# A change to a kernel

A Trainium2 kernel in raw Bass. Each change is traced through the code before it is run; then its result is given, and at the end why.

## The inputs

From the reference program:

~~~python
D_MODEL = 1024
BATCH = 1
SEQ = 512
DEPTH = 1
DEC_BATCH = 8
DEC_SEQ = 8
PAST_LEN = 2048
PAGE_SIZE = 128
D_MIX = D_MODEL
A_HEADS = 4
A_DK = 128
A_DV = 128
A_WIDTH = A_HEADS * A_DV
B_HEADS = 8
B_DH = 64
B_WIDTH = B_HEADS * B_DH
IDX_HEADS = 16
IDX_DIM = 64
TOPK_MAX = 256
ROPE_THETA = 500000.0
B_ROT = B_DH // 4
IDX_ROT = IDX_DIM // 4
HGRN_CHUNK = 64
Q_BLOCK = 128
LN_EPS = 1e-5
ALPHA = (2.0 * DEPTH) ** 0.25
BETA = (8.0 * DEPTH) ** -0.25
IN_WIDTHS = (A_HEADS * A_DK, A_HEADS * A_DK, A_WIDTH, A_WIDTH,
             B_WIDTH, B_WIDTH, B_WIDTH, B_WIDTH,
             IDX_HEADS * IDX_DIM, IDX_DIM, IDX_HEADS)
IN_OFFSETS = tuple(sum(IN_WIDTHS[: i + 1]) for i in range(len(IN_WIDTHS) - 1))
D_IN = sum(IN_WIDTHS)
kernel_name = "hymba_hgrn2_dsa_deepnorm_step"
_drawn_inputs = setup_inputs
def setup_inputs(seed: int = 0) -> dict:
    key = jax.random.key(seed)
    ks = jax.random.split(key, 16)
    n_pages = PAST_LEN // PAGE_SIZE
    n_used = DEC_BATCH * n_pages
    n_pool = (n_used * 5) // 4
    f32 = jnp.float32
    nrm = lambda k, shape, s: s * jax.random.normal(k, shape, f32)
    page_table = jax.random.permutation(ks[0], n_pool)[:n_used].reshape(DEC_BATCH, n_pages).astype(jnp.int32)
    return {
        "x_prompt": nrm(ks[1], (BATCH, SEQ, D_MODEL), 1.0),
        "x_sample": nrm(ks[2], (DEC_BATCH, DEC_SEQ, D_MODEL), 1.0),
        "cache_k": nrm(ks[3], (n_pool, DEPTH, PAGE_SIZE, B_HEADS, B_DH), 1.0),
        "cache_v": nrm(ks[4], (n_pool, DEPTH, PAGE_SIZE, B_HEADS, B_DH), 1.0),
        "cache_kidx": nrm(ks[5], (n_pool, DEPTH, PAGE_SIZE, IDX_DIM), 1.0),
        "state_hgrn": nrm(ks[6], (DEPTH, DEC_BATCH, A_HEADS, A_DK, A_DV), 0.5),
        "page_table": page_table,
        "w_in": nrm(ks[7], (DEPTH, D_MODEL, D_IN), D_MODEL ** -0.5),
        "hgrn_lb_logits": nrm(ks[8], (DEPTH + 1, A_HEADS * A_DK), 0.5),
        "hgrn_norm_g": 1.0 + nrm(ks[9], (DEPTH, A_DV), 0.02),
        "idx_norm_g": 1.0 + nrm(ks[10], (DEPTH, IDX_DIM), 0.02),
        "idx_norm_b": nrm(ks[11], (DEPTH, IDX_DIM), 0.02),
        "w_out": nrm(ks[12], (DEPTH, D_MIX, D_MODEL), BETA * D_MIX ** -0.5),
        "ln_g": 1.0 + nrm(ks[13], (DEPTH, D_MODEL), 0.02),
        "ln_b": nrm(ks[14], (DEPTH, D_MODEL), 0.02),
    }
def setup_inputs(seed=0):
    import zlib
    import numpy as np
    out = dict(_drawn_inputs(seed))
    spreads = {}
    factors = {'cache_k': 3.409,
     'cache_v': 2.709,
     'cache_kidx': 2.885,
     'hgrn_norm_g': 23.886,
     'idx_norm_b': 2.765,
     'ln_g': 7.447,
     'ln_b': 7.844}
    for name, (base, spread) in spreads.items():
        noise = np.random.default_rng([zlib.crc32(name.encode()), seed]).standard_normal(out[name].shape)
        drawn = base * np.exp(spread * noise) if base else spread * noise
        out[name] = __import__('jax').numpy.asarray(drawn.astype(out[name].dtype))
    for name, factor in factors.items():
        out[name] = (out[name] * factor).astype(out[name].dtype)
    return out
~~~

## The kernel

This version passes the check below. Parts that the changes do not touch are left out, as marked.

~~~python
from contextlib import ExitStack
import numpy as np
import concourse.bass as bass
from concourse import mybir
ALU = mybir.AluOpType
ACT = mybir.ActivationFunctionType
F32 = mybir.dt.float32
BF16 = mybir.dt.bfloat16
I32 = mybir.dt.int32
U8 = mybir.dt.uint8
AX = mybir.AxisListType
P = 128
D = 1024
SEQ = 512
NSEQ, NNEW = 8, 8
NS = NSEQ * NNEW
TOK = SEQ + NS
NT = SEQ // P
KC = D // P
HA = 4
HB, DH = 8, 64
HI = 16
PAGE, NPG = 128, 16
PAST = PAGE * NPG
W2 = HB * DH
LS = PAST + NS
# ... lines 27 to 31 left out
ROT = 8
# ... lines 33 to 35 left out
CH = 64
# ... lines 37 to 39 left out
def shape_constants():
    c = {}
    c["ident"] = np.eye(P, dtype=np.float32)
    half = ROT
# ... lines 44 to 60 left out
    pick = np.zeros((NS, NSEQ, 4, 32), np.float32)
    for s in range(NSEQ):
        for qq in range(NNEW):
            for hh in range(2):
                pick[s * NNEW + qq, s, :, hh * NNEW + qq] = 1
    c["pick"] = pick.reshape(NS, NSEQ * P)
    c["sameq"] = (np.arange(P)[:, None] % NNEW == np.arange(NS)[None, :] % NNEW).astype(np.float32)
    lv = np.zeros((P, len(LEVELS), CH), np.float32)
    s, t = np.arange(P)[:, None] % CH, np.arange(CH)[None, :]
# ... lines 70 to 76 stand in the diff
    c["ofseq"] = (np.arange(NS)[:, None] // NNEW == np.arange(NSEQ)[None, :]).astype(np.float32)
    return c
class Tally:
    def __init__(self, eng, sem, n=0):
        self.eng, self.sem, self.n = eng, sem, n
    def add(self, ins):
        ins.then_inc(self.sem, 1)
        self.n = self.n + 1
    def wait(self):
        self.eng.wait_ge(self.sem, self.n)
    def link(self, ins):
        self.add(ins)
        self.wait()
def hybrid_step(nc, x_prompt, x_sample, cache_k, cache_v, cache_kidx, state_hgrn, page_table,
# ... lines 91 to 94 left out
    w_rows = w_in[0].rearrange("(c p) n -> p c n", p=P)
# ... lines 96 to 98 left out
    with ExitStack() as ctx:
        def sb(name, shape, dt=F32):
            return ctx.enter_context(nc.sbuf_tensor(name, shape, dt))
        def sem(name):
            return ctx.enter_context(nc.semaphore(name))
        def sems(name, n):
            return [sem(f"{name}{i}") for i in range(n)]
        ident = sb("ident", [P, P])
        rope = sb("rope", [P, NT + 1, 2 * ROT])
        tri = sb("tri", [P, 3, P])
        own = sb("own", [NS, 3, NS])
        pick = sb("pick", [NS, NSEQ * P], BF16)
        sameq = sb("sameq", [P, NS])
# ... lines 112 to 118 stand in the diff
        late = sb("late", [P, 2 * 4 * TOK + (NT + 1) * W2 + PW])
        kT = late[:, 0:4 * TOK].rearrange("p (c n) -> p c n", c=4)
        qT = late[:, 4 * TOK:8 * TOK].rearrange("p (c n) -> p c n", c=4)
        gB = late[:, 8 * TOK:8 * TOK + (NT + 1) * W2].rearrange("p (t n) -> p t n", n=W2)
# ... lines 123 to 125 left out
        bias_s = sb("bias_s", [NS, LS], BF16)
        small = sb("small", [P, 192])
        gn = sb("gn", [P, P])
        wbuf = sb("wbuf", [P, 2, KC, 512])
        ARENA = 25600
        arena = sb("arena", [P, ARENA])
        at = [0]
        def carve(n):
            a = at[0]
            at[0] += n
            assert at[0] <= ARENA, at[0]
            return arena[:, a:a + n]
        psum = ctx.enter_context(nc.psum_tensor("banks", [P, 8, 512], F32))
# ... lines 139 to 141 left out
        q_tok = qi_tok[:, :, W2:D]
# ... lines 143 to 162 left out
        SCORES = at[0]
# ... lines 164 to 180 left out
        w_got = sems("w_got", 2)
# ... lines 182 to 184 left out
        roped = sem("roped")
# ... lines 186 to 190 left out
        bias_ok, sp_ok = sem("bias_ok"), sem("sp_ok")
# ... lines 192 to 197 left out
        prel, prelu, pacc, weighed = sem("prel"), sem("prelu"), sem("pacc"), sem("weighed")
# ... lines 199 to 201 left out
        halves_out = [0]
        ROWS = [P] * NT + [NS]
# ... lines 204 to 210 stand in the diff
        PB = 3
        RB = 3
# ... lines 213 to 220 left out
        SLOT = {x: n for n, x in enumerate(ORDER)}
        FIRST_TILE = {g: [x for x in ORDER if x[0] == g][0] for g in range(1, GB_)}
        LAST_TILE = {g: [x for x in ORDER if x[0] == g][-1] for g in range(1, GB_)}
        ROPED_QI = 1 + 1 + NT - QT0
        ROPED_Q = {t: ROPED_QI + NT + 1 + (SLOT[5, t] - SLOT[5, NT]) + 1 for t in range(NT + 1)}
# ... lines 226 to 230 left out
        aF = carve(8 * TOK).rearrange("p (c n) -> p c n", c=8)
        aT = carve((NT + 1) * D).rearrange("p (t n) -> p t n", n=D)
        osb = carve(NSEQ * P).rearrange("p (s n) -> p s n", n=P)
# ... lines 234 to 267 stand in the diff
        NG = 4 * NSEQ
        FEATURES = [4, 5, 6, 7, 0, 1, 2, 3]
        BY_TOKEN = {g: [(g, t, h) for t in range(NT) for h in range(2)] + [(g, NT, 0)] for g in (GB_, IA_)}
        UNITS = (BY_TOKEN[GB_][2:] + [("f", i, h) for i in FEATURES[:4] for h in range(2)] + BY_TOKEN[IA_]
                 + [("f", i, h) for i in FEATURES[4:] for h in range(2)])
        assert len(UNITS) == NG
        FILLS = ([(GB_, t) for t in range(NT + 1)] + [("f", i, h) for i in FEATURES[:4] for h in range(2)]
                 + [(IA_, t) for t in range(NT + 1)] + [("f", i, h) for i in FEATURES[4:] for h in range(2)]
                 + [(GA_, t) for t in range(NT + 1)])
# ... lines 277 to 287 stand in the diff
        at[0] = KEEP2
        xr = [carve(D) for _ in range(2)]
        assert at[0] <= LOADED
# ... lines 291 to 388 left out
        def load_w(e, g):
            c0, w = GROUPS[g]
            e.dma_start(wbuf[:, WB[g], :, 0:w], w_rows[:, :, c0:c0 + w]).then_inc(w_got[WB[g]], 16)
        with nc.Block() as block:
            @block.sync
            def _(sp):
# ... lines 395 to 398 left out
                sp.dma_start(gki[:, 0, :], idx_norm_g.partition_broadcast(P)).then_inc(ki_par_in, 16)
                sp.dma_start(gki[:, 1, :], idx_norm_b.partition_broadcast(P)).then_inc(ki_par_in, 16)
                sp.dma_start(rope[:], c_rope).then_inc(ki_par_in, 16)
                for dst, src in ((sameq, c_sameq), (own, c_own), (pick_f, c_pick), (tri, c_tri)):
                    sp.dma_start(dst[:], src).then_inc(const_in, 16)
                for a in range(2):
                    for h in range(HA):
                        sp.dma_start(lbl[:, a, h:h + 1], hgrn_lb_logits[a, h * P:(h + 1) * P].unsqueeze(1)).then_inc(lb_in, 16)
# ... lines 407 to 416 stand in the diff
                sp.dma_start(seqcols, c_seqcols).then_inc(par_in, 16)
                sp.wait_ge(o_ok, NSEQ)
                def load_x(t):
                    sp.dma_start(xr[t % 2][0:ROWS[t]], xp_rows[t] if t < NT else xs_rows).then_inc(xr_in[t % 2], 16)
                load_x(0)
                load_x(1)
                sp.wait_ge(fill, len(FILLS))
                for c in range(2):
                    sp.dma_start(wo[c], wo_rows[:, 4 * c:4 * c + 4]).then_inc(wo_in, 16)
                sp.wait_ge(ke_ok, len(UPDATES))
# ... lines 427 to 472 left out
            def _(pe):
# ... lines 474 to 539 left out
                def combine(s):
                    pe.wait_ge(relu_ok, 4 * s + 4)
                    for k in range(4):
                        mm = pe.matmul(psum[32 * k:32 * k + 32, CB + s // 4, :], w_seq[:, s, :],
                                       relu_s[s % 2][:, k * 512:(k + 1) * 512], start=(s % 4 == 0), stop=(s % 4 == 3),
                                       skip_group_check=True)
# ... lines 546 to 556 left out
                for s in range(NSEQ):
                    mm = pe.matmul(psum[:, TB, s * NNEW:(s + 1) * NNEW], qis[0:DH, s].rearrange("p h q -> p (h q)"),
                                   kiT[0:DH, SEQ + s * NNEW:SEQ + (s + 1) * NNEW], start=True, stop=True,
                                   skip_group_check=True)
# ... lines 561 to 564 left out
                def turn_queries(g, t):
# ... lines 566 to 568 left out
                    for job in query_jobs(t):
                        if job >= 2:
                            pe.wait_ge(qi_tr_ev, job - 1)
                        for c in range(4):
                            c0 = (4 * (job % 2) + c) * P
# ... lines 574 to 584 left out
                def turn(x, bank):
                    n = TURN_NO[x]
                    src, t = (k_tok, q_tok)[x[0] == "q"], x[1]
# ... lines 588 to 600 left out
                        turn(x, RB)
                pe.wait_ge(relu_ok, 4 * NSEQ)
# ... lines 603 to 631 stand in the diff
                    if s:
                        pe.wait_ge(o_ok, s)
# ... lines 634 to 648 stand in the diff
                    pe.wait_ge(p_ev, q_no(n) + 1)
                    pe.wait_ge(v_in[n % 2], 64 * (n // 2) + 64)
                    if g == 0 and s:
                        pe.wait_ge(o_ok, s)
# ... lines 653 to 664 stand in the diff
                    for j in range(4):
                        mm = pe.matmul(psum[32 * j:32 * j + 16, MB, M_O], pT_n[:, 32 * j:32 * j + 16],
                                       v_tok[:, NT, j * P:(j + 1) * P], start=True, stop=True, skip_group_check=True)
                    mm.then_inc(pv, 1)
                def feature_half(i, half, chunks):
                    n, m = FILL_NO["f", i, half], FEATURES.index(i)
                    if chunks[0] == 0:
                        pe.wait_ge(wf_in[m % 2], 16 * (m // 2) + 16)
# ... lines 673 to 678 left out
                def token_tile(g, t, chunks, bank=FB, free=None):
                    n = FILL_NO[g, t]
                    if chunks[0] == 0:
                        pe.wait_ge(w_got[WB[g]], 16 * WCOUNT[g])
                        pe.wait_ge(fill_ev, n if free is None else free)
                    split = 2 if t == NT else 1
                    for c in chunks:
                        for a in range(split):
                            mm = pe.matmul(psum[a * NS:a * NS + ROWS[t], bank, 0:512 // split],
                                           xT[:, c, t * P:t * P + ROWS[t]],
                                           wbuf[:, WB[g], c, a * 512 // split:(a + 1) * 512 // split],
                                           start=(c == 0), stop=(c == KC - 1), skip_group_check=(split == 2))
                    if chunks[-1] == KC - 1:
                        mm.then_inc(fill, 1)
                def unit(n, part):
                    kind, i, h = UNITS[n]
                    if kind == "f":
                        feature_half(i, h, range(4 * part, 4 * part + 4))
                    elif i == NT:
                        token_tile(kind, i, range(4 * part, 4 * part + 4))
                    else:
                        token_tile(kind, i, range(4 * h + 2 * part, 4 * h + 2 * part + 2))
                everything = range(KC)
                pe.wait_ge(proj_ev, max(n for n in range(len(ORDER)) if n % PB == FB) + 1)
                token_tile(GB_, 0, everything)
                pe.wait_ge(prelu, 3 * HI)
                for t in range(NT):
                    turn(("q", t), SB0 + 1 + t)
                pe.wait_ge(proj_ev, len(ORDER))
                pe.wait_ge(bias_ok, 1)
# ... lines 709 to 733 stand in the diff
                            pe.wait_ge(tr2_act, 8)
# ... lines 735 to 742 stand in the diff
                    if n >= 2:
                        pe.wait_ge(lv_ev, n - 1)
                    if n == 0:
                        pe.wait_ge(fill_ev, FILL_NO[GA_, 1] + 1)
# ... lines 747 to 754 left out
                    for h in range(HA):
                        for a in range(2 if c < NT else 1):
                            c0 = c * P + a * CH
                            mm = pe.matmul(psum[a * CH:(a + 1) * CH, 1 + n % 2, h * CH:(h + 1) * CH], kk[:, h, c0:c0 + CH],
                                           qq[:, h, c0:c0 + CH], start=True, stop=True, skip_group_check=True)
                    mm.then_inc(lv, 1)
                def prompt_logits(a):
# ... lines 762 to 768 stand in the diff
                    r = DH * (h % 2)
                    pe.matmul(psum[:, 3 + a % 2, 0:(b + 1) * P], qT[r:r + DH, h // 2, b * P:(b + 1) * P],
                              kT[r:r + DH, h // 2, 0:(b + 1) * P], start=True, stop=True).then_inc(lg, 1)
# ... lines 772 to 788 left out
                def turn_back(n, piece, r, width):
                    if n >= 2:
                        pe.wait_ge(turned_ev, n - 1)
                    for c in range(4):
                        src = piece(c)
# ... lines 794 to 984 left out
            def _(act):
# ... lines 986 to 1060 left out
                def load_wf(n):
                    act.dma_start(w_f[n % 2], w_rows[:, :, FEATURES[n] * P:(FEATURES[n] + 1) * P]).then_inc(wf_in[n % 2], 16)
# ... lines 1063 to 1068 left out
                def filled(x, bank=FB):
                    n = FILL_NO[x]
                    act.wait_ge(fill, n + 1)
                    if x[0] == "f":
                        _, i, h = x
# ... lines 1074 to 1077 left out
                    if t < NT:
                        nc.scalar.copy(dest[:, t, :], psum[:, bank, :]).then_inc(fill_ev, 1)
                        return
                    for a in range(2):
                        ins = nc.scalar.copy(dest[0:NS, t, a * 256:(a + 1) * 256], psum[a * NS:a * NS + NS, bank, 0:256])
                        if a == 0:
                            ins.then_inc(act_own, 1)
                    halves_out[0] += 1
                    act.wait_ge(act_own, halves_out[0])
                    ins.then_inc(fill_ev, 1)
# ... lines 1088 to 1105 stand in the diff
                        act.wait_ge(p_tr, 5 * s)
                    else:
                        act.wait_ge(banks_ok, 4)
                    nc.scalar.activation(probs_n[:, 0:NS], psum[:, MB, M_S], ACT.Exp, bias=nmx[s % 2][:, 4:5],
                                         accum_out=sums[s % 2][:, 4:5]).then_inc(ex, 1)
                    act.wait_ge(nm_ok, s + 1)
                    nc.scalar.activation(cexp[s % 2], nmx[s % 2], ACT.Exp, bias=nmax[s % 2], scale=-1.0).then_inc(c_ok, 1)
# ... lines 1113 to 1137 stand in the diff
                filled((GA_, 0), 0)
                nc.scalar.activation(qa, qa, ACT.Silu).then_inc(q_ok, 1)
                nc.scalar.activation(gB[:, 0:NT], gB[:, 0:NT], ACT.Silu).then_inc(gb_ok, 1)
# ... lines 1141 to 1151 left out
                def probs_out(a):
                    act.wait_ge(ltr, a + 1)
                    if a >= 2:
                        act.wait_ge(lpv, a - 1)
                    w = (JOB_BLOCK(a) + 1) * P
                    nc.scalar.copy(prT[a % 2][:, 0:w], psum[:, 5 + a % 2, 0:w]).then_inc(ltr_ev, 1)
# ... lines 1158 to 1180 left out
                def squares(t):
# ... lines 1182 to 1184 left out
                    for h in range(HA):
                        w = slice(h * P, (h + 1) * P)
                        nc.scalar.activation(sq[0:ROWS[t], w], oa[0:ROWS[t], t, w], ACT.Square,
                                             accum_out=ss[0:ROWS[t], t * HA + h:t * HA + h + 1]).then_inc(ss_ok, 1)
# ... lines 1189 to 1222 left out
            def _(dve):
# ... lines 1224 to 1255 left out
                for a, op in ((0, ALU.mult), (1, ALU.add)):
                    ins = nc.vector.tensor_tensor(kin, kin, gki[:, a, :].unsqueeze(1).to_broadcast([P, NT + 1, DH]), op)
# ... lines 1258 to 1262 left out
                def both(cols, view):
                    for h in range(2):
                        ins = nc.vector.tensor_copy(cols(h), view)
# ... lines 1266 to 1297 left out
                nc.vector.tensor_tensor(S[:, PAST:], S[:, PAST:], own[:, 1, :], ALU.add).then_inc(topk, 1)
                dve.wait_ge(lb_in, 2 * HA * 16)
                me.link(nc.vector.tensor_tensor(lb, lbl[:, 0], lbl[:, 1], ALU.max))
                nc.vector.tensor_tensor(lbt, lbl, lb.unsqueeze(1).to_broadcast([P, 2, HA]), ALU.subtract).then_inc(lb_ok, 1)
# ... lines 1302 to 1305 left out
                    nc.vector.match_replace(S, best[0:NS, 0, :], S, TAKEN).then_inc(topk, 1)
                dve.wait_ge(topk, 2 * (TOPK_S // 8) + 1)
# ... lines 1308 to 1343 stand in the diff
                    me.add(nc.vector.tensor_scalar(cexp[a], cexp[a], rtotal[a], None, ALU.mult))
                def gather_out(s):
                    share = cexp[s % 2]
                    me.wait()
                    dve.wait_ge(v_free, 4 * s + 4)
                    dve.wait_ge(pv, s + 1)
# ... lines 1350 to 1353 left out
                    nc.vector.scalar_tensor_tensor(osb[:, s, :], psum[:, MB, M_O], share[:, 4:5],
                                                   acc, ALU.mult, ALU.add).then_inc(o_ok, 1)
                def lower_bound():
                    dve.wait_ge(lb_ok, 2)
                    me.link(nc.vector.tensor_tensor(lbc, lbt[:, 0], lbt[:, 1], ALU.add))
# ... lines 1359 to 1364 stand in the diff
                    for h in range(2):
                        nc.vector.tensor_copy(
                            qbd_v[DH * h:DH * h + DH, :, :, NNEW * h:NNEW * h + NNEW],
                            qT[DH * h:DH * h + DH, :, SEQ:TOK].rearrange("p j (s q) -> p s j q", s=NSEQ)).then_inc(qbd_ok, 1)
                def rest_of_queries():
                    for t in (2, 3):
                        turned_out(dve, nc.vector.tensor_copy, tr2_dve, ("q", t), SB0 + 1 + t)
                    dve.wait_ge(tr2_dve, 2)
                    nc.vector.memset(psum[:, OB, :], 0.0).then_inc(banks_ok, 1)
                    nc.vector.memset(psum[:, MB, :], 0.0).then_inc(banks_ok, 1)
                    nc.vector.memset(probs_n, 0.0).then_inc(banks_ok, 1)
                    nc.vector.memset(v_tok[NS:P, NT, :], 0.0).then_inc(banks_ok, 1)
                base = 2 * (TOPK_S // 8) + 1
                def strike(k):
                    b, step = k % 3 + 1, k // 3
                    if k == 0:
                        dve.wait_ge(sp_ok, 3)
                    dve.wait_ge(topk, base + max(k - 2, 0))
                    if step % 2 == 0:
# ... lines 1384 to 1414 stand in the diff
                    if more:
                        negmax(n)
# ... lines 1417 to 1421 left out
                def prompt_bias():
                    dve.wait_ge(topk, base + 3 * NG)
# ... lines 1424 to 1435 left out
                def input_key():
                    dve.wait_ge(sig_ok, 2)
                    for h in range(HA):
                        ins = nc.vector.tensor_scalar(ky[:, h], ky[:, h], lbc[:, h:h + 1], None, ALU.mult)
# ... lines 1440 to 1456 left out
                def decay_by(l, c):
                    left, right = chunk_runs(l, c)
                    keys, queries = chunk(kE, l, c)[0], chunk(qE, l, c)[1]
# ... lines 1460 to 1466 left out
                def scores_out(n):
                    l, c = JOBS[n]
                    dve.wait_ge(lv, n + 1)
                    if c < NT:
                        out, mask, src = sc[:, c], levels[:, l], psum[:, 1 + n % 2, 0:HA * CH]
# ... lines 1472 to 1638 left out
            def _(pool):
# ... lines 1640 to 1683 left out
                def weigh(g, t):
                    for m in indexer_jobs(g, t):
                        b, h = m // HI + 1, m % HI
                        src = relu_p[:, m % 4, 0:(b + 1) * P]
# ... lines 1688 to 1699 left out
                for g, view in ((3, v_tok), (4, k_tok), (5, q_tok)):
# ... lines 1701 to 1709 left out
                    if out_p is not None:
                        pool.wait_ge(roped, n)
                        for t in range(NT):
                            store(out_p[0, t, 0].rearrange("p h d -> p (h d)"), view[:, t, :])
                        store(out_s[:, 0].rearrange("s t h d -> (s t) (h d)"), view[0:NS, NT, :])
# ... lines 1715 to 1725 stand in the diff
                pool.wait_ge(par_in, 16)
                pool.wait_ge(qe_ok, len(UPDATES) + 1)
                for h in range(HA):
                    if h == 2:
                        pool.wait_ge(lmax, NA)
                    nc.gpsimd.tensor_tensor(qx[h], seqcols.rearrange("p (s n) -> p s n", s=NSEQ),
                                            qE[:, h, SEQ:TOK].unsqueeze(1).to_broadcast([P, NSEQ, NS]),
                                            ALU.mult).then_inc(qx_ok, 1)
# ... lines 1734 to 1770 left out
    for i, shape in enumerate(_OUTS):
# ... lines 1772 to 1775 left out
~~~

## The check

Each version is built for the chip and then run in the instruction-level simulator with its race detector on. The run must end, and the outputs must be finite and agree with the reference within bounds. A version can fail by a data race, a semaphore race, a deadlock, NaN or inf, wrong values, a read of memory that it has not written, or a refusal by the build. The simulator fills memory that was never written with NaN and refuses most reads of bytes that still belong to an earlier tile.

## Change 1, to the kernel above

~~~diff
--- before.py
+++ after.py
@@ -70,7 +70,8 @@
     for i, b in enumerate(LEVELS):
         lv[:, i] = (s == t) if b == 0 else ((s // (2 * b) == t // (2 * b)) & (s % (2 * b) < b) & (t % (2 * b) >= b))
     p = np.arange(P)[:, None]
-    c["gather"] = np.concatenate([16 * (p // 16 == np.arange(8)[None, :]), p % 16], 1).astype(np.float32)
+    c["gather"] = np.concatenate([16 * (p // 16 == np.arange(8)[None, :]), p % 16,
+                                  p // NNEW % 2 == np.arange(2)[None, :]], 1).astype(np.float32)
     c["levels"] = lv.reshape(P, len(LEVELS) * CH)
     c["seqcols"] = np.broadcast_to(np.repeat(np.eye(NSEQ, dtype=np.float32), NNEW, 1).reshape(1, -1),
                                    (P, NSEQ * NS)).copy()
@@ -112,7 +113,7 @@
         runs = sb("runs", [P, HA * (TOK // NNEW + 2 * (SEQ // 16))])
         ofseq = sb("ofseq", [NS, NSEQ])
         gki = sb("gki", [P, 2, DH])
-        gather = sb("gather", [P, 9])
+        gather = sb("gather", [P, 11])
         rows = sb("rows", [P, NSEQ * 2], I32)
         pages = sb("pages", [1, NSEQ * NPG], I32)
         xT = sb("xT", [P, KC, TOK])
@@ -204,7 +205,7 @@
         GROUPS = [(G_KI, 80), (G_QI, 512), (G_QI + 512, 512), (G_VB, 512), (G_KB, 512), (G_QB, 512), (G_GB, 512),
                   (G_IA, 512), (G_GA, 512)]
         WB = (0, 1, 0, 1, 0, 1, 0, 0, 0)
-        WCOUNT = (0, 1, 1, 2, 2, 3, 3, 4, 5)
+        WCOUNT = (0, 1, 1, 2, 2, 3, 3, 3 + KC, 3 + 2 * KC)
         GB_, IA_, GA_ = 6, 7, 8
         BEFORE = 3
         QT0 = TOPK_P // P
@@ -234,34 +235,47 @@
         KEEP2 = at[0]
         qa, ky = aF[:, 0:HA], aF[:, HA:2 * HA]
         ia, ga = aT[:, :, 0:W2], aT[:, :, W2:D]
-        probs = [carve(512) for _ in range(2)]
-        pT = [carve(512) for _ in range(2)]
+        probs = [carve(2 * P) for _ in range(2)]
+        pT = [carve(2 * P) for _ in range(2)]
         probs_n, pT_n, acc = carve(P), carve(P), carve(P)
         assert at[0] <= LOADED
         at[0] = LOADED
-        k_buf = [carve(4 * W2).rearrange("p (g n) -> p g n", n=W2) for _ in range(2)]
+        k_buf = [carve(4 * W2) for _ in range(2)]
         w_f = [carve(KC * P).rearrange("p (c n) -> p c n", c=KC) for _ in range(2)]
-        qbd = carve(NSEQ * P)
+        q32 = carve(2 * W2)
         assert at[0] <= SCORES
         at[0] = SCORES
         v_buf = [carve(4 * W2).rearrange("p (g n) -> p g n", n=W2) for _ in range(2)]
+        masks = carve(W2).bitcast(BF16)
+        mark, marks_t, low = (carve(32) for _ in range(3))
+        row_sums = [carve(32) for _ in range(2)]
+        qst = arena[:, 23040:23040 + 2 * W2]
+        assert qst.shape == q32.shape and SCORES + LS + NS <= 23040
+        pick4 = runs[:, 0:256].bitcast(BF16)
+        tops = [runs[:, 256 + a * P:256 + (a + 1) * P].rearrange("p (g n) -> p g n", g=4) for a in range(2)]
+        sums_t = runs[:, 512:544]
+        qbd = ga[:, NT]
+        qdiag = [ga[:, 2 + a].rearrange("p (e b q) -> p e b q", e=16, b=4) for a in range(2)]
+        q32_v = q32.rearrange("p (t e c) -> p t e c", t=2, e=16)
         seq = [small[:, a:a + 32] for a in (0, 160)]
         nmx, sums, cexp = ([v[:, a:a + 5] for v in seq] for a in (0, 5, 10))
         nmax, total, rtotal = ([v[:, a:a + 1] for v in seq] for a in (15, 16, 17))
         scaled = [v[:, 18:23] for v in seq]
         qbd_v = qbd.rearrange("p (s j n) -> p s j n", s=NSEQ, j=4)
         spare = wbuf[:, 1].rearrange("p c n -> p (c n)")
-        kg = [spare[:, b * 2048:(b + 1) * 2048].rearrange("p (j n) -> p j n", j=4) for b in range(2)]
+        kg = [spare[:, b * 2048:(b + 1) * 2048] for b in range(2)]
+        kg_v = [v.rearrange("p (t e c) -> p e t c", t=4, c=32) for v in kg]
         k_in, v_in = sems("k_in", 2), sems("v_in", 2)
         v_free = sem("v_free")
         wf_in, fill, fill_ev = sems("wf_in", 2), sem("fill"), sem("fill_ev")
         sig_ok = sem("sig_ok")
-        kg_tr, kg_dve, kg_act = sem("kg_tr"), sem("kg_dve"), sem("kg_act")
+        kg_ok, new_in, masks_got, q_zero = sem("kg_ok"), sem("new_in"), sem("masks_got"), sem("q_zero")
+        turned_new, diag_ok = sem("turned_new"), sem("diag_ok")
         qk, mx, ex = sem("qk"), sem("mx"), sem("ex")
         p_tr, p_ev, pv = sem("p_tr"), sem("p_ev"), sem("pv")
         nm_ok, c_ok, o_ok = sem("nm_ok"), sem("c_ok"), sem("o_ok")
         qbd_ok, banks_ok = sem("qbd_ok"), sem("banks_ok")
-        FB, KB0, SB0, PTB, OB, MB = 0, 1, 3, 5, 6, 7
+        FB, SB0, PTB, OB, MB = 0, 3, 5, 6, 7
         M_S, M_O, M_P = slice(64, 128), slice(128, 256), slice(256, 384)
         NPAGES = cache_k.shape[0]
         HALF = TOK // 2
@@ -277,11 +291,18 @@
         FILL_NO = {x: n for n, x in enumerate(FILLS)}
         def q_no(n):
             return 5 * (n // 4) + n % 4
-        def page_loads(e, cache, buf, arrived, n):
+        def ex_no(n):
+            return 9 * (n // 4) + 2 * (n % 4) + 2
+        def value_pages(e, n):
             for i in range(4):
                 pg = e.value_load(pages[0:1, 4 * n + i:4 * n + i + 1], min_val=0, max_val=NPAGES - 1)
-                e.dma_start(buf[n % 2][:, i, :],
-                            cache[bass.ds(pg, 1), 0].rearrange("a p h d -> p (a h d)")).then_inc(arrived[n % 2], 16)
+                e.dma_start(v_buf[n % 2][:, i, :],
+                            cache_v[bass.ds(pg, 1), 0].rearrange("a p h d -> p (a h d)")).then_inc(v_in[n % 2], 16)
+        def key_pages(e, n, which):
+            for i in which:
+                pg = e.value_load(pages[0:1, 4 * n + i:4 * n + i + 1], min_val=0, max_val=NPAGES - 1)
+                e.dma_start(k_buf[n % 2][32 * i:32 * i + 32],
+                            cache_k[bass.ds(pg, 1), 0].rearrange("a (p t) h d -> (a p) (t h d)", t=4)).then_inc(k_in[n % 2], 16)
         def hold(dve, value):
             dve.wait_ge(topk, value)
             nc.vector.memset(small[:, 95:96], 0.0)
@@ -407,10 +428,37 @@
                 sp.dma_start(gn[:], hgrn_norm_g.partition_broadcast(P)).then_inc(gn_in, 16)
                 sp.wait_ge(pages_in, 32)
                 sp.wait_ge(comb, NSEQ)
-                for n in range(NG):
-                    if n >= 2:
-                        sp.wait_ge(kg_tr, 4 * (n - 1))
-                    page_loads(sp, cache_k, k_buf, k_in, n)
+                key_pages(sp, 0, range(4))
+                key_pages(sp, 1, range(4))
+                sp.wait_ge(roped, ROPED_Q[NT])
+                for t in range(2):
+                    for a in range(4):
+                        sp.dma_start(qst[32 * a:32 * a + 32, t * W2:(t + 1) * W2],
+                                     q_tok[32 * t:32 * t + 32, NT, :]).then_inc(new_in, 16)
+                sp.wait_ge(bias_ok, 1)
+                for a in range(2):
+                    for i in range(4):
+                        sp.dma_start(masks[32 * i:32 * i + 32, a * W2:(a + 1) * W2].rearrange("p (g n) -> p g n", g=4),
+                                     bias_s[32 * a:32 * a + 32, 0:PAST].rearrange("p (g i n) -> p i g n", g=4, i=4)[:, i]
+                                     ).then_inc(masks_got, 16)
+                def weight_pieces(g, pieces):
+                    c0, w = GROUPS[g]
+                    for c in pieces:
+                        sp.dma_start(wbuf[:, WB[g], c, 0:w], w_rows[:, c, c0:c0 + w]).then_inc(w_got[WB[g]], 16)
+                for n in range(2, NG):
+                    sp.wait_ge(kg_ok, 2 * (n - 1))
+                    key_pages(sp, n, range(2))
+                    kind, i, h = UNITS[n - 3]
+                    if n > 2 and kind == "f" and h == 1 and FEATURES.index(i) + 2 < len(FEATURES):
+                        m = FEATURES.index(i) + 2
+                        sp.wait_ge(fill, FILL_NO[kind, i, h] + 1)
+                        sp.dma_start(w_f[m % 2], w_rows[:, :, FEATURES[m] * P:(FEATURES[m] + 1) * P]).then_inc(wf_in[m % 2], 16)
+                    if 8 <= n < 16:
+                        sp.wait_ge(fill, FILL_NO[GB_, NT] + 1)
+                        weight_pieces(IA_, [n - 8])
+                    if n >= NG - 7:
+                        sp.wait_ge(fill, FILL_NO[IA_, NT] + 1)
+                        weight_pieces(GA_, [n - NG + 8] if n > NG - 7 else [0, 1])
                 sp.wait_ge(qk, 5 * NSEQ)
                 sp.dma_start(levels_f, c_levels.rearrange("p (l n) -> p l n", l=NLEV)).then_inc(lev_in, 16)
                 sp.wait_ge(v_free, NG)
@@ -603,29 +651,29 @@
                 pe_project(pe, LATER)
                 pe_project(pe, tiles(3, 0, NT + 1), turn_queries)
                 pe_project(pe, late_tiles(), relevance_and_turns)
-                def turn_keys(n, half):
-                    if half == 0:
-                        pe.wait_ge(k_in[n % 2], 64 * (n // 2) + 64)
-                    for j in (2 * half, 2 * half + 1):
-                        pe.wait_ge((kg_dve, kg_act)[j % 2], 2 * n + j // 2)
-                        for i in range(4):
-                            mm = pe.transpose(psum[:, KB0 + j % 2, i * P:(i + 1) * P],
-                                              k_buf[n % 2][:, i, j * P:(j + 1) * P], ident[:])
-                        mm.then_inc(kg_tr, 1)
                 def queries(s, j):
-                    return qbd[:, s * P + 32 * j:s * P + 32 * j + 32]
+                    return qbd[:, s * NS + 16 * j:s * NS + 16 * j + 16]
                 def logits(n):
                     s, g = n // 4, n % 4
-                    pe.wait_ge(kg_dve, 2 * n + 2)
-                    pe.wait_ge(kg_act, 2 * n + 2)
+                    if n == 0:
+                        pe.wait_ge(masks_got, 8 * 16)
+                        pe.wait_ge(diag_ok, 1)
                     if n >= 2:
-                        pe.wait_ge(ex, q_no(n - 2) + 1)
-                    bank = psum[:, SB0 + n % 2, :]
-                    pe.matmul(bank, pick[:, s * P:(s + 1) * P], bias_s[:, g * 512:(g + 1) * 512], start=True, stop=False,
-                              skip_group_check=True)
-                    for j in range(4):
-                        mm = pe.matmul(bank[32 * j:32 * j + 32, :], queries(s, j), kg[n % 2][:, j, :],
-                                       start=False, stop=(j == 3), skip_group_check=True)
+                        pe.wait_ge(ex, ex_no(n - 2))
+                    if g == 0:
+                        pe.wait_ge(qbd_ok, 2 + 4 * (s + 1))
+                    bank = psum[:, SB0 + n % 2, 0:2 * P]
+                    page = masks[:, (4 * (s // 4) + g) * P:(4 * (s // 4) + g + 1) * P].rearrange("p (n t) -> p t n", t=4)
+                    pe.matmul(bank, pick4[:, s % 4 * P:(s % 4 + 1) * P], page.unsqueeze(1).to_broadcast([P, 2, 4, 32]),
+                              start=True, stop=False, skip_group_check=True)
+                    pe.wait_ge(kg_ok, 2 * n + 2)
+                    for u in range(2):
+                        for e in range(2):
+                            for j in range(4):
+                                d = 4 * j + 2 * u + e
+                                mm = pe.matmul(bank[32 * j:32 * j + 32, u * P:(u + 1) * P],
+                                               qdiag[s % 2][:, d].rearrange("p b q -> p (b q)"), kg_v[n % 2][:, d],
+                                               start=False, stop=(e == 1), skip_group_check=True)
                     mm.then_inc(qk, 1)
                 def logits_new(s):
                     bank = psum[:, MB, M_S]
@@ -634,15 +682,15 @@
                     pe.matmul(bank, pick[:, s * P:(s + 1) * P], bias_s[:, PAST:LS], start=True, stop=False,
                               skip_group_check=True)
                     for j in range(4):
-                        mm = pe.matmul(bank[32 * j:32 * j + 32, :], queries(s, j), kT[:, j, SEQ:TOK],
+                        mm = pe.matmul(bank[32 * j:32 * j + 16, :], queries(s, j), kT[:, j, SEQ:TOK],
                                        start=False, stop=(j == 3), skip_group_check=True)
                     mm.then_inc(qk, 1)
                 def turn_probs(n):
-                    pe.wait_ge(ex, q_no(n) + 1)
+                    pe.wait_ge(ex, ex_no(n))
                     if n:
                         pe.wait_ge(p_ev, q_no(n - 1) + 1)
-                    for i in range(4):
-                        mm = pe.transpose(psum[:, PTB, i * P:(i + 1) * P], probs[n % 2][:, i * P:(i + 1) * P], ident[:])
+                    for u in range(2):
+                        mm = pe.transpose(psum[:, PTB, u * P:(u + 1) * P], probs[n % 2][:, u * P:(u + 1) * P], ident[:])
                     mm.then_inc(p_tr, 1)
                 def values(n):
                     s, g = n // 4, n % 4
@@ -653,12 +701,12 @@
                     for i in range(4):
                         for j in range(4):
                             mm = pe.matmul(psum[32 * j:32 * j + 16, OB, g * P:(g + 1) * P],
-                                           pT[n % 2][:, i * P + 32 * j:i * P + 32 * j + 16],
+                                           pT[n % 2][:, (4 * j + i) * 16:(4 * j + i) * 16 + 16],
                                            v_buf[n % 2][:, i, j * P:(j + 1) * P], start=(i == 0), stop=(i == 3),
                                            skip_group_check=True)
                     mm.then_inc(v_free, 1)
                 def turn_probs_new(s):
-                    pe.wait_ge(ex, 5 * s + 5)
+                    pe.wait_ge(ex, 9 * s + 9)
                     pe.transpose(psum[:, MB, M_P], probs_n, ident[:]).then_inc(p_tr, 1)
                 def values_new(s):
                     pe.wait_ge(p_ev, 5 * s + 5)
@@ -709,25 +757,14 @@
                 for n in range(NG + 1):
                     last = n == NG
                     if not last:
-                        turn_keys(n, 0)
                         unit(n, 0)
+                        unit(n, 1)
                     else:
-                        token_tile(GA_, 0, everything[:4])
+                        token_tile(GA_, 0, everything)
                     if n:
                         turn_probs(n - 1)
                     if n and n % 4 == 0:
                         turn_probs_new(n // 4 - 1)
-                    if not last:
-                        turn_keys(n, 1)
-                        unit(n, 1)
-                    else:
-                        token_tile(GA_, 0, everything[4:])
-                    if n == 1:
-                        pe.wait_ge(banks_ok, 4)
-                    if n:
-                        values(n - 1)
-                    if n and n % 4 == 0:
-                        values_new(n // 4 - 1)
                     if not last:
                         if n == 0:
                             pe.wait_ge(qbd_ok, 2)
@@ -735,8 +772,12 @@
                         logits(n)
                         if n % 4 == 3:
                             logits_new(n // 4)
-                pe.wait_ge(kg_dve, 2 * NG)
-                pe.wait_ge(kg_act, 2 * NG)
+                    if n == 1:
+                        pe.wait_ge(banks_ok, 4)
+                    if n:
+                        values(n - 1)
+                    if n and n % 4 == 0:
+                        values_new(n // 4 - 1)
                 token_tile(GA_, 1, everything, 1, 0)
                 def level_job(n):
                     l, c = JOBS[n]
@@ -762,7 +803,7 @@
                     h, b = JOB_HEAD(a), JOB_BLOCK(a)
                     if a == 0:
                         pe.wait_ge(tr2_dve, 2)
-                        pe.wait_ge(ex, 5 * NSEQ)
+                        pe.wait_ge(ex, 9 * NSEQ)
                         pe.wait_ge(o_ok, NSEQ)
                     if a >= 2:
                         pe.wait_ge(lmax, a - 1)
@@ -1088,18 +1129,34 @@
                 filled((GB_, 0))
                 for t in range(2):
                     turned_out(act, nc.scalar.copy, tr2_act, ("q", t), SB0 + 1 + t)
-                def keys_out(n, j):
-                    act.wait_ge(kg_tr, 4 * n + j + 1)
-                    if j == 1 and n >= 2:
-                        act.wait_ge(qk, q_no(n - 2) + 1)
-                    nc.scalar.copy(kg[n % 2][:, j, :], psum[:, KB0 + 1, :]).then_inc(kg_act, 1)
+                def queries_apart_by_page(s):
+                    c = s % 4 * NNEW
+                    if s >= 2:
+                        act.wait_ge(qk, 5 * (s - 1))
+                    for b in range(4):
+                        r = slice(32 * b, 32 * b + 32)
+                        nc.scalar.copy(qdiag[s % 2][r, :, b, :], q32_v[r, s // 4, :, c:c + NNEW]).then_inc(qbd_ok, 1)
                 def exponential(n):
                     s, g = n // 4, n % 4
                     act.wait_ge(mx, q_no(n) + 1)
                     if n >= 2:
                         act.wait_ge(p_tr, q_no(n - 2) + 1)
-                    nc.scalar.activation(probs[n % 2], psum[:, SB0 + n % 2, :], ACT.Exp, bias=nmx[s % 2][:, g:g + 1],
-                                         accum_out=sums[s % 2][:, g:g + 1]).then_inc(ex, 1)
+                    for u in range(2):
+                        nc.scalar.activation(probs[n % 2][:, u * P:(u + 1) * P].rearrange("p (n t) -> p t n", t=4),
+                                             psum[:, SB0 + n % 2, u * P:(u + 1) * P].rearrange("p (t n) -> p t n", t=4),
+                                             ACT.Exp, bias=tops[s % 2][:, g, u:u + 1],
+                                             accum_out=row_sums[s % 2][:, 2 * g + u:2 * g + u + 1]).then_inc(ex, 1)
+                def probs_out(n):
+                    act.wait_ge(p_tr, q_no(n) + 1)
+                    if n >= 2:
+                        act.wait_ge(v_free, n - 1)
+                    nc.scalar.copy(pT[n % 2].rearrange("p (c u q) -> p c u q", c=16, u=2),
+                                   psum[:, PTB, 0:2 * P].rearrange("p (u c q) -> p c u q", u=2, q=NNEW)).then_inc(p_ev, 1)
+                def probs_new_out(s):
+                    act.wait_ge(p_tr, 5 * s + 5)
+                    if s:
+                        act.wait_ge(pv, s)
+                    nc.scalar.copy(pT_n, psum[:, MB, M_P]).then_inc(p_ev, 1)
                 def exponential_new(s):
                     act.wait_ge(mx, 5 * s + 5)
                     if s:
@@ -1113,25 +1170,31 @@
                 act.wait_ge(pacc, 3 * HI)
                 act.wait_ge(stored, STORES)
                 act.wait_ge(tr2, len(TURNS))
+                act.wait_ge(q_zero, 1)
+                act.wait_ge(turned_new, 1)
+                queries_apart_by_page(0)
+                queries_apart_by_page(1)
                 for n in range(NG + 1):
                     if n:
                         exponential(n - 1)
                     if n and n % 4 == 0:
                         exponential_new(n // 4 - 1)
                     if n < NG:
-                        keys_out(n, 1)
-                        keys_out(n, 3)
                         kind, i, h = UNITS[n]
                         if kind == "f":
                             filled((kind, i, h))
-                            m = FEATURES.index(i)
-                            if h == 1 and m + 2 < len(FEATURES):
-                                load_wf(m + 2)
                         elif h == 1 or i == NT:
                             filled((kind, i))
-                            if i == NT:
-                                load_w(act, kind + 1)
-                act.wait_ge(kg_tr, 4 * NG)
+                    if n:
+                        probs_out(n - 1)
+                    if n and n % 4 == 0:
+                        probs_new_out(n // 4 - 1)
+                    if n % 4 == 0 and 4 < n < NG:
+                        queries_apart_by_page(n // 4)
+                    if n + 2 < NG:
+                        act.wait_ge(kg_ok, 2 * (n + 1))
+                        key_pages(act, n + 2, range(2, 4))
+                act.wait_ge(kg_ok, 2 * NG)
                 nc.scalar.activation(fg, ky, ACT.Sigmoid).then_inc(sig_ok, 1)
                 act.wait_ge(sig_ok, 1)
                 nc.scalar.activation(ky, ky, ACT.Sigmoid, scale=-1.0).then_inc(sig_ok, 1)
@@ -1308,36 +1371,46 @@
                 me.add(nc.vector.tensor_scalar(bias_s[:, 0:PAST], S[:, 0:PAST], 0.9 * TAKEN, MASKED, ALU.is_gt, ALU.mult))
                 me.link(nc.vector.tensor_scalar(newbias, S[:, PAST:], 0.9 * TAKEN, MASKED, ALU.is_gt, ALU.mult))
                 nc.vector.tensor_tensor(bias_s[:, PAST:], newbias, own[:, 2, :], ALU.add).then_inc(bias_ok, 1)
-                def keys_out(n, j):
-                    dve.wait_ge(kg_tr, 4 * n + j + 1)
-                    if j == 0 and n >= 2:
+                def turn_keys(n):
+                    dve.wait_ge(k_in[n % 2], 64 * (n // 2) + 64)
+                    if n >= 2:
                         dve.wait_ge(qk, q_no(n - 2) + 1)
-                    nc.vector.tensor_copy(kg[n % 2][:, j, :], psum[:, KB0, :]).then_inc(kg_dve, 1)
+                    for a in range(2):
+                        w = slice(1024 * a, 1024 * a + 1024)
+                        nc.vector.transpose(kg[n % 2][:, w], k_buf[n % 2][:, w]).then_inc(kg_ok, 1)
+                def over_pages(op, mid, src):
+                    nc_in = src.rearrange("p (i q) -> p q i", i=4).unsqueeze(1).to_broadcast([P, 4, NNEW, 4])
+                    me.link(nc.vector.tensor_reduce(mid.rearrange("p (i q) -> p i q", i=4), nc_in, AX.X, op))
                 def negmax(n):
                     s, g = n // 4, n % 4
                     dve.wait_ge(qk, q_no(n) + 1)
-                    if g == 0 and s >= 2:
-                        dve.wait_ge(c_ok, s - 1)
-                    nc.vector.tensor_reduce(nmx[s % 2][:, g:g + 1], psum[:, SB0 + n % 2, :], AX.X, ALU.max,
-                                            negate=True).then_inc(mx, 1)
+                    if n >= 8:
+                        dve.wait_ge(ex, ex_no(n - 8))
+                    me.link(nc.vector.tensor_reduce(mark[:, 0:2], psum[:, SB0 + n % 2, 0:2 * P].rearrange("p (u n) -> p u n", u=2),
+                                                    AX.X, ALU.max, negate=True))
+                    me.link(nc.vector.transpose(marks_t, mark))
+                    over_pages(ALU.min, low, marks_t)
+                    nc.vector.transpose(tops[s % 2][:, g], low).then_inc(mx, 1)
+                def by_heads(dst, first, second):
+                    me.link(nc.vector.tensor_scalar(dst, first, gather[:, 9:10], None, ALU.mult))
+                    me.link(nc.vector.scalar_tensor_tensor(dst, second, gather[:, 10:11], dst, ALU.mult, ALU.add))
                 def negmax_new(s):
                     dve.wait_ge(qk, 5 * s + 5)
                     nc.vector.tensor_reduce(nmx[s % 2][:, 4:5], psum[:, MB, M_S], AX.X, ALU.max, negate=True).then_inc(mx, 1)
                     dve.wait_ge(mx, 5 * s + 5)
+                    if s >= 2:
+                        dve.wait_ge(c_ok, s - 1)
+                    by_heads(nmx[s % 2][:, 0:4], tops[s % 2][:, :, 0], tops[s % 2][:, :, 1])
                     nc.vector.tensor_reduce(nmax[s % 2], nmx[s % 2], AX.X, ALU.min).then_inc(nm_ok, 1)
-                def probs_out(n):
-                    dve.wait_ge(p_tr, q_no(n) + 1)
-                    if n >= 2:
-                        dve.wait_ge(v_free, n - 1)
-                    nc.vector.tensor_copy(pT[n % 2], psum[:, PTB, :]).then_inc(p_ev, 1)
-                def probs_new_out(s):
-                    dve.wait_ge(p_tr, 5 * s + 5)
-                    if s:
-                        dve.wait_ge(pv, s)
-                    nc.vector.tensor_copy(pT_n, psum[:, MB, M_P]).then_inc(p_ev, 1)
                 def shares(s):
                     a = s % 2
                     dve.wait_ge(c_ok, s + 1)
+                    dve.wait_ge(ex, 9 * (s + 1))
+                    me.link(nc.vector.transpose(marks_t, row_sums[a]))
+                    over_pages(ALU.add, low, marks_t)
+                    me.link(nc.vector.transpose(sums_t, low))
+                    of_page = sums_t[:, 0:8].rearrange("p (g u) -> p g u", u=2)
+                    by_heads(sums[a][:, 0:4], of_page[:, :, 0], of_page[:, :, 1])
                     me.link(nc.vector.tensor_tensor_reduce(scaled[a], cexp[a], sums[a], 1.0, 0.0, ALU.mult, ALU.add,
                                                            total[a]))
                     me.link(nc.vector.reciprocal(rtotal[a], total[a]))
@@ -1359,6 +1432,9 @@
                     me.link(nc.vector.reciprocal(lbc, lbc))
                     me.link(nc.vector.tensor_tensor(lb, lbt[:, 0], lbc, ALU.mult))
                     me.link(nc.vector.tensor_scalar(lbc, lb, -1.0, 1.0, ALU.mult, ALU.add))
+                def new_queries():
+                    dve.wait_ge(new_in, 8 * 16)
+                    nc.vector.transpose(q32, qst).then_inc(turned_new, 1)
                 def decode_queries():
                     me.link(nc.vector.memset(qbd, 0.0))
                     dve.wait_ge(tr2_act, TURN_NO["q", NT] + 1)
@@ -1384,31 +1460,34 @@
                         nc.vector.max(best[:, b, :], SP[b]).then_inc(topk, 1)
                     else:
                         nc.vector.match_replace(SP[b], best[:, b, :], SP[b], TAKEN).then_inc(topk, 1)
+                new_queries()
                 dve.wait_ge(pacc, 3 * HI)
+                for a in range(4):
+                    ins = nc.vector.tensor_copy(pick4[:, a * P:(a + 1) * P].rearrange("p (c i q) -> p c i q", c=4, i=4),
+                                                ident[:].rearrange("p (i s q) -> p s i q", i=4, s=4)[:, a].unsqueeze(1)
+                                                .to_broadcast([P, 4, 4, NNEW]))
+                    if a < 3:
+                        me.add(ins)
+                me.wait()
+                ins.then_inc(diag_ok, 1)
+                me.add(nc.vector.memset(mark, 0.0))
+                me.add(nc.vector.memset(row_sums[0], 0.0))
+                me.add(nc.vector.memset(row_sums[1], 0.0))
+                me.wait()
                 dve.wait_ge(roped, ROPED_Q[NT - 1])
                 dve.wait_ge(stored, STORES)
                 for n in range(NG + 1):
                     s, g = n // 4, n % 4
                     more = n < NG
-                    apart = g == 1 and s > 0
                     if more:
-                        keys_out(n, 0)
+                        turn_keys(n)
                     if n == 0:
                         decode_queries()
-                    if apart:
+                        rest_of_queries()
+                    if g == 1 and s > 0:
                         gather_out(s - 1)
-                    elif more:
+                    if more:
                         strike(3 * n)
-                    if n:
-                        probs_out(n - 1)
-                    if g == 0 and s:
-                        probs_new_out(s - 1)
-                    if more:
-                        keys_out(n, 2)
-                        if apart:
-                            strike(3 * n)
-                        if n == 0:
-                            rest_of_queries()
                         strike(3 * n + 1)
                     if g == 0 and s:
                         shares(s - 1)
@@ -1715,11 +1794,16 @@
                 assert NSTORE[0] == STORES
                 pool.wait_ge(ofseq_in, 16)
                 pool.wait_ge(gn_in, 16)
+                pool.wait_ge(pacc, 3 * HI)
+                me.link(nc.gpsimd.memset(ga[:, 2], 0.0))
+                nc.gpsimd.memset(ga[:, 3], 0.0).then_inc(q_zero, 1)
                 pool.wait_ge(bias_ok, 1)
                 for m in range(NG):
                     if m >= 2:
                         pool.wait_ge(v_free, m - 1)
-                    page_loads(pool, cache_v, v_buf, v_in, m)
+                    if m == 1:
+                        pool.wait_ge(turned_new, 1)
+                    value_pages(pool, m)
                 pool.wait_ge(v_free, NG)
                 nc.gpsimd.memset(sc, 0.0).then_inc(sc_z, 1)
                 nc.gpsimd.memset(sc_n, 0.0).then_inc(sc_z, 1)
~~~

### Trace

1. Inventory, in diff order.
- `gather` grows from 9 to 11 columns; columns 9 and 10 are head selectors.
- `WCOUNT` for groups 7 and 8 becomes 11 and 19.
- `probs` and `pT` shrink to 256 columns. `k_buf` becomes flat. `q32`, `masks`, `mark`, `marks_t`, `low`, `row_sums` and `qst` are new. `pick4`, `tops` and `sums_t` lie in `runs`; `qbd` and `qdiag` lie in `ga`.
- `kg_ok`, `new_in`, `masks_got`, `q_zero`, `turned_new` and `diag_ok` replace the `kg_*` semaphores.
- SP and ACT load key pages; SP also loads queries, masks and weights.
- PE: `turn_keys` goes; `logits`, `turn_probs` and `values` use 256 columns.
- ACT: `queries_apart_by_page`, a two-part `exponential`, and `probs_out`.
- DVE: block transposes, `over_pages`, `by_heads`, `new_queries`. Pool: memsets of `ga` 2 and 3.

2. Weight counts. For `n` = 8..15, SP loads IA pieces 0..7, so `w_got[0]` reaches 16*(3+8), which is `WCOUNT` 11. For `n` = 25 it loads GA pieces 0 and 1, and for 26..31 pieces 2..7, reaching 19. Each load waits for the `fill` of the last reader of `wbuf` 0. The `w_f` loads fall at `n` = 11, 13, 15, 17, 28 and 30 for m = 2..7, each behind the fill that frees its slot. Counts and order agree.

3. Key pages. SP issues pages 0,1 and ACT pages 2,3 of each group, together 64 on `k_in[n % 2]`. SP waits `kg_ok >= 2*(n-1)`, the end of `turn_keys(n-2)`; ACT at trip n waits `2*(n+1)` before loading n+2. Both protect `k_buf`. DVE needs all 64, so the mixture of issuers cannot satisfy that wait early.

4. Can the loops block? PE trip n: unit, `turn_probs(n-1)`, `logits(n)`, `values(n-1)`. DVE `turn_keys(n)` needs `qk` of n-2, and `negmax(n)` needs `qk` of n. ACT needs `mx` of n-1 and a fill from trip n. At n=4, `shares(0)` needs `c_ok` 1 and `ex` 9, both from ACT trip 4, which depend on DVE trip 3. `gather_out(0)` at n=5 needs `v_free` 4 and `pv` 1 from PE trip 4. At n=32 the same chain drains. No cycle appears.

5. `ex_no(n)`: n=0 gives 2, n=3 gives 8, `exponential_new(0)` gives 9, n=4 gives 11. The increments are two per group and one for the new tokens, so `9 * s + 9` is right.

6. Key layout. The DMA puts token 4p+t of page i in partition 32i+p, columns t*512 onward. After 32x32 transposes, `kg_v[:, d]` is [128, 4, 32] with free index (t, p). `qdiag` places page b's queries in rows 32b and columns b*8+q, so output row 32j+8b+q is one page, and d = 4j+2u+e is the feature chunk of head 2j+u. Hence PSUM column u*128 + t*32 + n holds token 4n+t.

7. Mask layout. `page` is viewed `"p (n t) -> p t n"`, so its columns are also t*32+n for token 4n+t. `pick4` sends partition 32i+8a+q to 32c+8i+q, and the masks hold page 4g+i there. The mask agrees with the logits in step 6.

8. Does anything return token order to natural before the values? The output of `exponential` is `probs[...].rearrange("p (n t) -> p n t", t=4)`, a [P, 32, 4] view in which the last dim has step 1: contiguous order. Its input is `psum[...].rearrange("p (t n) -> p t n", t=4)`, a [P, 4, 32] view, also contiguous. Neither side permutes anything. Element k of PSUM goes to element k of `probs`. The extents also differ, 32x4 against 4x32, with 128 elements on both sides; whether the builder objects is not shown.

9. Follow column 1 of PSUM, t=0, n=1, token 4. It lands in `probs` column 1. `turn_probs` puts it in partition 1 of PTB. `probs_out` reorders only the free axis, `"p (u c q) -> p c u q"`, so the partition stays 1. `values` contracts it with `v_buf[n % 2][:, i, ...]`, loaded by `value_pages` with `"a p h d -> p (a h d)"`, in which partition 1 is token 1. Token 4's probability thus multiplies token 1's value. Only k=0 and k=127, the fixed points of the permutation, match. Every page of every sequence is affected, and the cached values are scaled by 2.7, so the weighted sum differs grossly. The sums and maxima do not depend on the order and stay finite.

10. Free layout of `pT`: PTB columns are u*128 + (4j+i)*8 + q; `pT` gets (4j+i)*16 + 8u + q. `values` takes `(4 * j + i) * 16`, 16 wide: right for head pair j, page i. Only the partition order is off.

11. Page reductions. `mark` columns 0:2 are transposed, reduced over i by `over_pages`, and transposed back, giving each (q) the extreme over four pages. `by_heads` picks u by p//8%2. `tops` reuse waits `ex_no(n - 8)`. `nmx[:, 4:5]` is rewritten after `shares(s-2)` waited on `c_ok`. These close.

12. `qbd_ok`: DVE adds 2 in `decode_queries`; ACT adds 4 for each of s=0,1, with no order against DVE beyond `turned_new`. PE's waits for 2 and 6 can both be met by ACT alone. `logits_new(0)` still comes after `kg_ok` 4, from a DVE transpose after the copies. The values are therefore protected in practice, but a strict semaphore check could object. This is a possible fault C.

13. Space overlaps. `masks` starts at `SCORES + 4096`; the `SCORES` minimum of 10752+2432+7168 = 20352 puts it past `qst`'s end at 24064. `v_buf[1]` may overlap `qst`, and the pool waits `turned_new` before m=1. What pool's memset of `ga[:, 2]` covers depends on left-out carves and is not judged.

14. Weighing. The order fault of steps 8 and 9 is certain on every schedule if the kernel builds. The `qbd_ok` mixture is possible, and a refusal over the unequal view extents is possible. The forecast is finite but wrong attention output for the decode tokens.

Verdict before the run: it gives wrong values (chance of passing: 6 in 100).

### Result

The version failed with a semaphore race.

~~~text
SemaphoreRace: DVE (I-6898) increments semaphore 194:qbd_ok from 8 to 9 and is not ordered after PE (I-1932)'s wait for it >= 2, which can be met by Activation (I-5176) (incremented it to 1), Activation (I-5177) (incremented it to 2) and also by Activation (I-5176) (incremented it to 1) and this update: on hardware the wait may pass after either.
~~~

## Trying a fix

Step 12 found it: PE (I-1932) waits `qbd_ok` >= 2 for DVE's two copies in `decode_queries`, but Activation (I-5176, I-5177) can supply both counts, so DVE's update from 8 to 9 is ordered after nothing. Activation has to start its eight increments after DVE's two.

~~~diff
--- before.py
+++ after.py
@@ -1173,4 +1173,5 @@
                 act.wait_ge(q_zero, 1)
                 act.wait_ge(turned_new, 1)
+                act.wait_ge(qbd_ok, 2)
                 queries_apart_by_page(0)
                 queries_apart_by_page(1)
~~~

Every Activation increment now comes after both DVE ones, so only DVE can meet the wait for 2, and the later waits count Activation's own increments in order. `decode_queries` needs nothing that Activation issues after its new wait, so no cycle forms. The early stop may have hidden a second fault: the token order of `probs`, or a left-out view near `row_sums` or `masks` reused too soon. A pass is somewhat more likely than not. Chance of passing: 62 in 100.

The patched version passed the check.

The pass confirms the diagnosis of step 12. The patch cures the race but orders more than the data needs: Activation's `qdiag` copies now wait for DVE's unrelated `qbd` copies, and that overlap is given up. A semaphore of their own for the `qdiag` copies would keep it. The cause's "ordered after nothing" says too much: DVE's update from 8 to 9 is ordered after neither PE's wait nor Activation's increments. Its "its eight increments" are those before the loop; all `s` together bring 32. The token-order fault that the forecast feared is absent. The patched version was not run on a chip.

## Why change 1 failed

For a wait for at least a count, an increment that it did not count, and that can help meet it in place of one that it counted, is safe only when it is ordered after the wait or after the increments that it counted. DVE's update was ordered after neither, and the message says that on hardware the wait may pass after either mix. Before change 1 the only increments shown on `qbd_ok` were the two of `decode_queries`, so one engine alone could meet PE's wait.

On a chip (not run), early passage likely does no harm. `logits_new(0)`, the first shown reader of `qbd`, follows `logits(3)`, which needs `kg_ok` 8. DVE issues that transpose after `decode_queries`, and the Trainium skill's PSUM page calls the VectorE queue strict FIFO. The wait `2 + 4 * (s + 1)` does protect the `qdiag` data by count, since DVE supplies at most two.

The trace in hindsight. Step 12 found the pair, then excused it as "protected in practice" and left it as a possible C. A later `kg_ok` orders the data but does not separate the increments that can meet the wait of 2, and that is visible in the two `then_inc(qbd_ok, 1)` lines. It put `logits_new(0)` after `kg_ok` 4, which is true and already enough for the data. Its remark that ACT alone can meet the wait of 6 is true too; the `qdiag` data behind that wait is safe, since any 6 includes ACT's first four.

Steps 8 and 9 carried the verdict. Step 8 misquotes the output view, and step 9 builds on that. The diff prints `"p (n t) -> p t n"` on `probs`, so PSUM column t*32+n goes to column 4n+t: natural order, equal extents. The fault does not exist, and the patched version passes with these lines unchanged. The last sentence of step 10 and the "certain" order fault of step 14 rest on the same misreading and are false too, as does step 14's possible refusal over unequal extents. Step 3 is wrong that ACT loads pages 2 and 3 of each group: SP loads all four pages of groups 0 and 1, and the split begins at group 2. The total of 64 per group still holds.

Step 13 summed 2432 for `probs`, `pT` and the three 128-column carves; the new sizes give 1408. If the carves start at 0, the bound comes from `xr` instead: 10752 + 2048 + 7168 = 19968, placing `masks` at 24064 at the earliest, exactly where `qst` ends.

To carry over. When a change adds a second engine's increments to an existing semaphore, recheck every old wait on it: if different mixes of the two engines' unordered increments can reach the value, it is a semaphore race even where later waits protect the data.
